# A change to a kernel

A Trainium2 kernel in raw Bass. Each change is traced through the code before it is run; then its result is given, and at the end why.

## The inputs

From the reference program:

~~~python
D_MODEL = 1024
BATCH = 1
SEQ = 256
DEPTH = 1
N_MIXERS = 2
EPS = 1e-6
ATT_Q_HEADS = 16
ATT_KV_HEADS = 4
ATT_GROUP = ATT_Q_HEADS // ATT_KV_HEADS
ATT_HEAD_DIM = 64
WINDOW = 128
ATT_BLOCK = 128
REL_BUCKETS = 32
REL_MAX_DIST = 128
RET_HEADS = 4
RET_QK_DIM = D_MODEL // RET_HEADS
RET_V_DIM = 2 * RET_QK_DIM
RET_CHUNK = 128
ROPE_BASE = 10000.0
FFN_HIDDEN = -(-8 * D_MODEL // (3 * 256)) * 256
DEPTH_2 = 2
GRID_W = 64
CTX_LEN = 256
LN_EPS = 1e-5
HEAD_DIM = 64
N_HEADS_A = D_MODEL // (2 * HEAD_DIM)
V_DIM = 2 * HEAD_DIM
QK_W = N_HEADS_A * 2 * HEAD_DIM
V_W = N_HEADS_A * V_DIM
ATTN_OUT = V_W
ATTN_SCALE = HEAD_DIM ** -0.5
Q_BLOCK = 128
ROPE_AXIS_PAIRS = HEAD_DIM // 4
CHUNK = 128
SGU_GROUPS = 4
SGU_W = D_MODEL // 2
SGU_GC = SGU_W // SGU_GROUPS
AB_IN = 2 * QK_W + V_W + 2 * SGU_W
AB_OUT = ATTN_OUT + SGU_W
AB_SPLITS = [QK_W, 2 * QK_W, 2 * QK_W + V_W, 2 * QK_W + V_W + SGU_W]
POOL_WINDOWS = (2, 4, 8, 16)
N_POOL_GROUPS = len(POOL_WINDOWS)
P_HEADS = 8
def setup_inputs(seed=0):
    out = dict(first_inputs(seed))
    for name, value in second_inputs(seed + 1).items():
        if name != "x":
            out[name + "_2"] = value
    return out
def setup_inputs(seed=0):
    import zlib
    import numpy as np
    out = dict(_drawn_inputs(seed))
    spreads = {}
    factors = {'att_sink': 64.0,
     'mix_norm_pre': 3.535,
     'mix_norm_post': 2.702,
     'ffn_norm_post': 3.246,
     'ada_b_2': 2.995,
     'diff_lam_2': 5.476,
     'diff_norm_g_2': 23.652,
     'sgu_ln_g_2': 22.225,
     'sgu_ln_b_2': 45.488,
     'sgu_b_2': 7.431,
     'pool_scale_2': 4.878}
    for name, (base, spread) in spreads.items():
        noise = np.random.default_rng([zlib.crc32(name.encode()), seed]).standard_normal(out[name].shape)
        drawn = base * np.exp(spread * noise) if base else spread * noise
        out[name] = __import__('jax').numpy.asarray(drawn.astype(out[name].dtype))
    for name, factor in factors.items():
        out[name] = (out[name] * factor).astype(out[name].dtype)
    return out
~~~

## The kernel

This version passes the check below. Parts that the changes do not touch are left out, as marked.

~~~python
from contextlib import ExitStack
import numpy as np
import concourse.bass as bass
from concourse import mybir
F32 = mybir.dt.float32
F32R = mybir.dt.float32r
U32 = mybir.dt.uint32
I32 = mybir.dt.int32
ALU = mybir.AluOpType
ACT = mybir.ActivationFunctionType
X = mybir.AxisListType.X
D = 1024
EPS = 1e-6
LN_EPS = 1e-5
ALPHA = 4.0 ** 0.25
HID = 2816
NEG = -1e30
QKV, WO, FI, FO, IN, AO, END = 0, 6, 10, 32, 43, 59, 65
QKV_ORDER = [0, 1, 4, 5, 2, 3]
WIN_ORDER = [0, 4, 8, 1, 5, 9, 2, 6, 10, 3, 7, 11, 14, 15, 12, 13]
AO_ORDER = [0, 1, 2, 4, 5, 3]
MOD_SLICE = [0, 1, 2, 3, 3, 4, 5, 6, 7, 8]
RING = list(range(2, 11)) + [13, 14, 15]
class Once:
    def __init__(self, e):
        self.e, self.seen = e, {}
    def wait_ge(self, sem, value):
        if self.seen.get(id(sem), 0) < value:
            self.e.wait_ge(sem, value)
            self.seen[id(sem)] = value
def vada(m):
    return m + 1 + min(max(m - 23, 0), 8)
def quarters(n):
    return 8 if IN <= n < AO and 4 <= WIN_ORDER[n - IN] < 12 else 4
def make_plan():
    plan = []
    P = lambda *t: plan.append(t)
    turn = [0]
    def bank(rot):
        turn[0] += 1
        return rot[turn[0] % len(rot)]
    def ada(*ms):
        for m in ms:
            P("lda", m)
            P("ada", m)
    def gemm(n, *banks):
        for q in range(quarters(n)):
            P("gq", n, q, *banks)
    def split(n):
        P("split", n, 0)
        P("split", n, 1)
    def mod(s, b):
        P("modp", s, b)
        P("mod", s, b)
    def xt(i, c, b):
        P("xp", i, c, b)
        P("xt", i, c, b)
        if c:
            P("xl", i, c - 1)
        if c == 7:
            P("xl", i, c)
    def row(w, h, b):
        if h == 0:
            P("rowv", w)
        else:
            P("rowp", w, h - 1, b)
            P("rowa", w, h - 1, b)
# ... lines 68 to 175 left out
            split(n + 2)
    ada(42)
    P("rms", 3)
    P("addn", 1)
    P("ring3")
    P("ldctx")
    P("lam")
    P("gn8")
    for c in range(8):
        xt(2, c, 4 + c % 4)
    split(IN + 1)
    def products():
        group, rope, pend = 0, 0, None
        for i in range(16):
            n, tile = IN + i, WIN_ORDER[i]
            for q in range(quarters(n)):
                b = 6 + group % 2
                P("gq", n, q, b)
                if q in (2, 5) and pend is not None:
                    P("rope2", *pend)
                    pend = None
                if q == 3:
                    P("evac", n, b, rope)
                    if tile < 8:
                        pend = (rope, tile)
                        rope += 1
                    group += 1
                elif q == 7:
                    P("evc", n, b)
                    group += 1
                if q == quarters(n) - 1:
                    P("ldw", n + 2)
                    split(n + 2)
                yield
    steps = iter(range(43, 72))
    mods = {47: 6, 55: 7, 63: 8, 71: 9}
    due = []
    def step(b):
        while due:
            mod(due.pop(), b)
        m = next(steps, None)
        if m is not None:
            ada(m)
            if m in mods:
                due.append(mods[m])
    g = products()
    for k in range(20):
        if k < 8:
            xt(3, k, k % 4)
        if k % 5 == 4:
            step(5)
        next(g)
    for n in range(16):
        for k in range(5):
            if k == 0:
                P("ds", n)
            elif k == 1 and n:
                P("dt", n - 1)
            elif k == 2 and n:
                P("do", n - 1)
                if n % 4 == 0:
                    P("hs", n // 4 - 1)
            elif k == 3:
                P("dn", n)
                if n >= 4 and n % 4 == 1:
                    P("hs2", n // 4 - 1)
            elif k == 4 and n >= 4 and n % 4 in (2, 3):
                h = 2 * (n // 4 - 1) + n % 4 - 2
                P("xp", 4, h, 4)
                P("xt", 4, h, 4)
                P("xl", 4, h)
            if k == 1 or k == 4 and n < 12 and n % 2:
                step(5)
            if n >= 14 and k == 3:
                P("gn", n - 14)
            if n in (6, 7, 8) and k == 2:
                row(2, n - 6, 5)
            if k or n < 12:
                next(g)
    for _ in g:
        pass
    P("gn", 2)
    P("gn", 3)
    def part(i):
        n = AO + i
        for q in range(4):
            P("gq", n, q)
            yield
        if i < 4:
            P("ldw", n + 2)
            split(n + 2)
    g = part(0)
    P("dt", 15)
    next(g)
    P("gate", 0, 1)
    next(g)
    P("do", 15)
    P("hs", 3)
    next(g)
    P("gate", 1, 0)
    next(g)
    next(g, None)
    P("hs2", 3)
    g = part(1)
    next(g)
    P("gate", 2, 1)
    next(g)
    P("gate", 3, 0)
    next(g)
    P("xp", 4, 6, 2)
    P("xt", 4, 6, 2)
    P("xl", 4, 6)
    next(g)
    P("xp", 4, 7, 3)
    P("xt", 4, 7, 3)
    P("xl", 4, 7)
    next(g, None)
    for w in (3, 4, 5):
        P("rowv", w)
        step(2)
        g = part(w - 1)
        next(g)
        row(w, 1, 0)
        next(g)
        row(w, 2, 1)
        for _ in g:
            pass
    step(2)
    P("fold", 0)
    P("sc", 0)
    for _ in part(5):
        pass
    high = (4, 5, 6)
    ready = set()
    def route(ly, t, h):
        P("rt", ly, t, h, 0)
        yield
        yield
        for piece in range(1, 6):
            P("rt", ly, t, h, piece)
            if piece == 5:
                ready.add((ly, t, h))
            yield
# ... lines 319 to 322 left out
        def chunk(i, lo, hi):
            b = bank(high)
            if hi - lo == 256:
                for k in (0, 4):
                    P("pq", ly, s4, i, lo, hi, k, k + 4, b)
                    yield
            else:
                P("pq", ly, s4, i, lo, hi, 0, 8, b)
            P("pqe", ly, s4, i, lo, hi, b)
            yield
# ... lines 333 to 351 left out
    def rowsteps(w, b):
        P("rowv", w)
        yield
        for q in range(2):
            P("rowp", w, q, b)
            yield
            P("rowa", w, q, b)
            yield
    def between(ly):
        for t in range(2):
            P("x", 2 * (2 * ly) + t)
            yield
        if ly == 0:
            P("cols")
            yield
            for w in (6, 7, 8):
                yield from rowsteps(w, 3)
        else:
            yield from rowsteps(9, 3)
        P("ldr", 2 * ly + 1)
    def others(ly):
        for s4 in range(4):
            yield from keys_part(ly, s4)
            yield from route(ly, 0, 2 * s4 + 1)
        yield from between(ly)
        for h in range(8):
            for _ in route(ly, 1, h):
                yield
                yield
    def behind_peer(t):
        P("brn", t)
        yield
        yield
        yield
        for half in range(2):
            P("btp", t, half)
            yield
            P("bte", t, half)
        yield
        P("x", 2 + t)
        yield
    def pool_in(t, s2, b):
        for q in range(2):
            P("pi", t, s2, q, b)
            yield
            yield
        P("pie", t, s2, b)
    def experts(ly, t, g):
        for j in range(128):
            while (ly, t, j // 16) not in ready:
                next(g)
            n = 256 * ly + 128 * t + j
            P("ga", n)
            P("dot", n)
            P("tail", n)
            next(g, None)
    def rest(ly, g):
        yield from g
        if ly == 0:
            P("ldp", 0)
            P("ldp", 1)
            yield from behind_peer(0)
            yield from pool_in(0, 0, 4)
        else:
            P("frn", 0)
            yield
            P("x", 6)
            P("out", 0)
    for ly in range(2):
        P("rn", ly, 0)
        P("tt", ly, 0)
        P("rn", ly, 1)
        P("ldq", ly, 0)
        P("ldq", ly, 1)
        P("ldk", ly)
        g = others(ly)
        while not {(ly, 0, 0), (ly, "h")} <= ready:
# ... lines 429 to 432 left out
        for _ in g:
# ... lines 434 to 482 left out
    def __init__(self):
        self.n = 0
    def up(self):
        self.n += 1
        return self.n
NAME = {"xp": 3, "xt": 3, "mod": 2, "modp": 2, "gq": 3, "evac": 2, "rowp": 3, "rowa": 3, "pi": 4, "pie": 3, "band": 2, "grp": 2,
        "btp": 3, "bte": 3, "pqe": 5, "gate": 2}
class Places:
    def __init__(self, plan):
        self.at, count = {}, {}
        self.bank, self.ev, self.rs, self.rn = {}, {}, {}, {}
# ... lines 494 to 496 left out
        ev = rs = rn = tp = ta = tv = pq = 0
# ... lines 498 to 548 left out
                self.last_pq[a[0], a[1]] = pq
            if kind == "pqe":
                ly, s4, i, lo, hi, b = a
                for t in range(lo // 128, hi // 128):
                    self.pqe_for[ly, t, 2 * s4 + i // 2] = count[kind]
        w = {t: IN + i for i, t in enumerate(WIN_ORDER)}
        self.ev_g, self.ev_u = self.ev[w[15]], self.ev[w[13]]
        self.keys, self.values = [self.evc[w[4 + p]] for p in range(4)], [self.evc[w[8 + p]] for p in range(4)]
    def __call__(self, *name):
        return self.at[name]
    @staticmethod
    def on_dve(kind, t, half):
        return half == 1 and t == (0 if kind == "tt" else 1)
def build(nc, I, out):
    ctx = ExitStack()
    with ctx:
        BASE = 16512
        plan = make_plan()
        nth = Places(plan)
        where = tenants(plan)
        def at(name, kb, shape, dt=F32):
            return nc.alloc_sbuf_tensor_at(name, shape, dt, offset=BASE + int(kb * 1024))
        small_at = [52 * 1024]
        def sb(name, shape, dt=F32):
            n = 4 * int(np.prod(shape[1:]))
            o = small_at[0]
            small_at[0] += (n + 31) // 32 * 32
            assert small_at[0] <= 60 * 1024
            return nc.alloc_sbuf_tensor_at(name, shape, dt, offset=BASE + o)
        def sem(name):
            return ctx.enter_context(nc.semaphore(name))
        XS = at("XS", 0, [128, 2, D])
        H = at("H", 8, [128, 2, D])
        R = [at(f"R{i}", 16 + 4 * i, [128, D]) for i in range(6)]
        CP = at("CP", 40, [128, 912])
        ident, cosT, sinT = CP[:, 0:128], CP[:, 128:384], CP[:, 384:640]
        rotM, iota, flip = CP[:, 640:768], CP[:, 768:784], CP[:, 784:912]
        ACC = at("ACC", 44, [128, 2048])
        junk = at("junk", 60, [128, 1024])[:, :]
        XH, XL = at("XH", 64, [128, 8, 256], F32R), at("XL", 72, [128, 8, 256], F32R)
        WH = [at(f"WH{i}", 104 + 16 * i, [128, 2048], F32R) for i in range(2)]
        WL = [at(f"WL{i}", 112 + 16 * i, [128, 2048], F32R) for i in range(2)]
        XT = at("XT", 204, [128, 3, 256])
        QT, KT, VV = at("QT", 136, [128, 8, 256]), at("KT", 144, [128, 2, 256]), at("VV", 146, [128, 2, 256])
        BE = at("BE", 148, [128, 16, 384])
        Pb = [at(f"P{i}", kb, [128, 2, 256]) for i, kb in enumerate((172, 174, 176, 178, 202))]
        PTb = [at(f"PT{i}", 180 + 2 * i, [128, 4, 128]) for i in range(2)]
        ZB = at("ZB", 184, [128, 5, 16])
        AOH, AOL = at("AOH", 8, [128, 8, 256], F32R), at("AOL", 194, [128, 8, 256], F32R)
        tabk, relb, tabs = at("tabk", 186, [32, 1024]), at("relb", 190, [32, 16]), at("tabs", 191, [16, 512])
        GH, GL = at("GH", 136, [128, 22, 256], F32R), at("GL", 158, [128, 22, 256], F32R)
        SIL = [at(f"SIL{i}", 180 + 2 * i, [128, 512]) for i in range(3)]
        ACX = at("ACX", 190, [128, 2048])
        CH, CL = at("CH", 136, [128, 8, 256], F32R), at("CL", 144, [128, 8, 256], F32R)
        K2, V2, Q2 = at("K2", 152, [128, 8, 512]), at("V2", 168, [128, 4, D]), at("Q2", 184, [128, 8, 256])
        uT, gv = at("uT", 192, [128, 4, 256]), at("gv", 196, [128, 2, 512])
        RO = [at(f"RO{i}", 200 + 2 * i, [128, 512]) for i in range(2)]
        GSH, GSL = at("GSH", 136, [128, 4, 256], F32R), at("GSL", 140, [128, 4, 256], F32R)
        Eb = [at(f"E{i}", 24 + 2 * i, [128, 512]) for i in range(6)]
        aTb = [at(f"AT{i}", 36 + 2 * i, [128, 512]) for i in range(2)]
        OB = [at(f"OB{i}", 60 + 2 * i, [128, 4, 128]) for i in range(2)]
# ... lines 610 to 614 left out
        HT = at("HT", 64, [128, 8, 256])
        PQ, KK = at("PQ", 104, [128, 16, 256]), at("KK", 120, [128, 16, 128])
        SCR = at("SCR", 200, [128, 1280])
# ... lines 618 to 620 left out
        WS = [at(f"W{i}", 80 + 8 * i, [128, 2048]) for i in range(3)] + [
# ... lines 622 to 624 left out
        SM = at("SM", 200, [128, 3, 128])
        ones, one8 = sb("ones", [128, 128]), sb("one8", [128, 8])
        zero8, gn8 = sb("zero8", [128, 8]), sb("gn8", [128, 8])
        C1, C2, C3 = sb("C1", [128, 128]), sb("C2", [128, 128]), sb("C3", [128, 128])
        CS = sb("CS", [128, 24])
        MC = [sb(f"MC{i}", [128, 48]) for i in range(3)]
        MX = sb("MX", [128, 16])
        G1c, G2c, G2c2 = sb("G1c", [128, 16]), sb("G2c", [128, 8]), sb("G2c2", [128, 16])
        GN, tiny = sb("GN", [128, 1]), sb("tiny", [128, 1])
        SZ = sb("SZ", [128, 16])
        bs, mv = sb("bs", [128, 2, 2, 6]), sb("mv", [128, 2, 2])
        st = sb("st", [128, 64])
        SK = sb("SK", [128, 16])
        TV, TI, TF = sb("TV", [128, 2, 16]), sb("TI", [128, 2, 16], U32), sb("TF", [128, 2, 16])
        BV, BI = sb("BV", [128, 16]), sb("BI", [128, 16], U32)
        BA, BAf, IA = sb("BA", [128, 32], U32), sb("BAf", [128, 32]), sb("IA", [128, 48])
        EI = [sb(f"EI{i}", [128, 128], I32) for i in range(2)]
        GT = [sb(f"GT{i}", [128, 128]) for i in range(2)]
        DOT, CF, CG = sb("DOT", [128, 128]), sb("CF", [128, 128]), sb("CG", [128, 128])
        mg = sb("mg", [128, 2])
        lam = st[:, 16:17]
        PS = ctx.enter_context(nc.psum_tensor("PS", [128, 8, 512], F32))
        tab_d = nc.dram_tensor("rel_tab", [16, 512], F32, kind="Internal")
# ... lines 648 to 653 left out
        def small_src(name):
            a = I[name]
            if name in ("ln_g_2", "ln_b_2"):
                a = a[0, 1:2, :]
            if len(a.shape) == 1:
                return a.rearrange("(a b) -> a b", b=128)
            return a.rearrange("r (a b) -> (r a) b", b=128)
        def spread(src):
            return src.partition_broadcast(128).rearrange("p a n -> p (a n)")
        def yb(t):
            return PS[:, 4 + 2 * t:6 + 2 * t, :].rearrange("p a b -> p (a b)")
        def fb(t):
            return PS[:, 2 * t:2 * t + 2, :].rearrange("p a b -> p (a b)")
        def two(b):
            return PS[:, b, :].rearrange("p (c n) -> p c n", c=2)
        def chunk(x, i, t):
            return x[:, i, t * 128:(t + 1) * 128]
        def heads(ap):
            return ap.rearrange("p (a b) -> p a b", a=8)
# ... lines 673 to 698 left out
        def slot(*name):
            k, n, _ = where[name]
            return WS[k], d_gath[k] if name[0] == "ga" else d_slot[k], 16 * (n + 1)
        def vacated(name):
            kind, *a = name
            if kind == "ldw":
                return v_lo, 2 * a[0] + 2
            if kind == "lda":
                return v_ada, vada(a[0])
            if kind == "ldq":
                return p_pq, nth.last_pq[a[0], a[1] // 2]
            if kind == "ga":
                return p_dg, a[0] + 1
            if a[0] < 4:
                return p_pi, nth("pi", 1, a[0] // 2, a[0] % 2)
            if a[0] < 6:
                return (p_band, 8) if a[0] == 4 else (p_grp, 8)
            return p_po, 1
        def last_in(k):
            return [name for name, place in where.items() if place[0] == k][-1]
        y_free = [vacated(last_in(11)), vacated(last_in(12))]
        ROWS = [(MC[0][:, 16:24], R[0], R[1][:, :], 0.0), (MC[0][:, 40:48], R[1], junk, 0.0),
# ... lines 721 to 724 left out
        XTS = [(H, XH, XL, G1c, MC[0]), (H, XH, XL, G2c, MC[0][:, 24:32]), (XS, XH, XL, G1c, MC[1]),
# ... lines 726 to 739 left out
        def in_kind(n):
            t = WIN_ORDER[n - IN]
            return "q" if t < 4 else "k" if t < 8 else "v" if t < 12 else "u" if t < 14 else "g"
        def slab(w, r0, c0):
            return w[r0:r0 + 512, c0:c0 + 512].rearrange("(k p) n -> p k n", p=128)
        def by_k(ap, k):
            return ap[:, :].rearrange("p (k n) -> p k n", k=k)
        def arena(ly):
            return (p_part, 65) if ly == 0 else (p_po, 1)
        def tt_done(name):
            return nth.tt_a[name], nth.tt_v[name]
        block = ctx.enter_context(nc.Block())
        @block.sync
        def _(e):
            w = Once(e)
            for kind, *a in plan:
# ... lines 756 to 792 left out
                            r0 = 256 * (i - 6)
                            e.dma_start(by_k(d, 2), I["pool_w_out_2"][0][r0:r0 + 256, :].rearrange(
                                "(k p) n -> p k n", p=128)).then_inc(d_slot[k], 16)
                elif kind == "ldctx":
                    w.wait_ge(v_add, 4)
                    e.dma_start(H[:, :, :], I["ctx_2"].rearrange("b (t p) d -> p (b t) d", p=128)).then_inc(d_ctx, 16)
                elif kind == "lam":
                    w.wait_ge(v_add, 4)
                    e.dma_start(lamb, I["diff_lam_2"].rearrange("a f d -> a (f d)").partition_broadcast(128)
                                .rearrange("p a n -> p (a n)")).then_inc(d_lam, 16)
                elif kind == "gn" and a[0] == 0:
                    w.wait_ge(p_xt, nth("xp", 3, 7))
                    e.dma_start(lnr[:, 0:512], spread(I["sgu_ln_g_2"][0:1, :])).then_inc(d_gn, 16)
                    e.dma_start(lnr[:, 512:1024], spread(I["sgu_ln_b_2"][0:1, :])).then_inc(d_gn, 16)
                    e.dma_start(H[:, 1, 512:1024], spread(I["sgu_b_2"].rearrange("a g n -> a (g n)"))).then_inc(d_gn, 16)
                    e.dma_start(wsT, I["k_sguT"].rearrange("g q p -> q g p")).then_inc(d_gn, 16)
                elif kind == "fold":
                    ly = a[0]
                    if ly == 0:
                        w.wait_ge(v_add, 4)
                        w.wait_ge(p_do, 16)
                        w.wait_ge(p_row, 12)
                    else:
                        w.wait_ge(v_x, 4)
                    e.dma_start(R[5][:, :], spread(I["ln_g_2"][ly, 0:1, :])).then_inc(d_r5, 16)
                    e.dma_start(R[1][:, :], spread(I["ln_b_2"][ly, 0:1, :])).then_inc(d_r1, 16)
                elif kind == "ldr":
                    ly = a[0] // 2
                    w.wait_ge(v_x, 4 * ly + 2)
                    e.dma_start(R[5][:, :], spread(I["ln_g_2"][ly, 1:2, :])).then_inc(d_r5, 16)
                    w.wait_ge(p_row, 18 if ly == 0 else 20)
                    e.dma_start(R[1][:, :], spread(I["ln_b_2"][ly, 1:2, :])).then_inc(d_r1, 16)
                elif kind == "ldk":
# ... lines 826 to 834 left out
        def _(e):
            w = Once(e)
            for kind, *a in plan:
# ... lines 838 to 865 left out
                elif kind == "gn8":
                    w.wait_ge(v_gn, 1)
                    w.wait_ge(g_init, 4)
                    e.tensor_scalar(gn8[:, :], zero8[:, :], GN[:, 0:1], None, ALU.add).then_inc(g_gn8, 1)
                elif kind == "ga":
                    n = a[0]
                    ly, t, j = n // 256, n // 128 % 2, n % 128
                    k, _, before = where["ga", n]
                    w.wait_ge(v_ei, nth("rt", ly, t, j // 16, 5))
                    if before:
                        w.wait_ge(*vacated(before))
                    w.wait_ge(*arena(ly))
                    e.indirect_dma_start(out=WS[k][:, :], out_offset=None, in_=I[f"k_uv{ly}"][:, :],
                                         in_offset=bass.IndirectOffsetOnAxis(ap=EI[t][:, j:j + 1], axis=0)).then_inc(
                        d_gath[k], 16)
        @block.scalar
        def _(e):
            w = Once(e)
            def act(o, i, f, **kw):
                return e.activation(o, i, f, **kw)
            def sqrt_of(z, n):
                w.wait_ge(v_ms, n)
                act(z, z, ACT.Sqrt).then_inc(a_rt, 1)
            for kind, *a in plan:
# ... lines 890 to 892 left out
                elif kind == "rms":
# ... lines 894 to 904 left out
                    if r == 3:
                        w.wait_ge(p_row, 4)
                    act(junk, XS[:, 0, :] if r % 2 == 0 else yb(0), ACT.Square,
                        accum_out=st[:, 2 * r:2 * r + 1]).then_inc(a_sq, 1)
# ... lines 909 to 913 left out
                elif kind == "split":
# ... lines 915 to 918 left out
                    if n >= 2:
                        w.wait_ge(p_part, n - 1)
                    act(WH[n % 2][:, z], d[:, z], ACT.Copy).then_inc(a_hi, 1)
                elif kind == "xt":
# ... lines 923 to 926 left out
                    if c % 2:
                        w.wait_ge(p_xt, nth("xp", i, c))
                        if i == 4:
                            w.wait_ge(g_gn8, 1)
# ... lines 931 to 934 left out
                        act(z, PS[:, b, 0:256], ACT.Identity, scale=scale[:, c:c + 1],
                            bias=bias[:, c:c + 1]).then_inc(a_xtm, 1)
                        w.wait_ge(a_xtm, nth.turned_by["xt", i, c])
                    else:
                        w.wait_ge(v_xtm, nth.turned_by["xt", i, c])
                    if i == 3:
                        w.wait_ge(v_add, 4)
                    act(dh[:, c, :], z, ACT.Copy).then_inc(a_xth, 1)
                elif kind == "evac":
                    n = a[0]
                    b = a[1] if len(a) > 1 else nth.bank[n]
                    if n < IN:
                        w.wait_ge(p_part, n + 1)
                    elif quarters(n) == 8:
                        w.wait_ge(p_x, nth.dual[n])
                    else:
                        w.wait_ge(p_part, n + 1)
                    if n < WO and QKV_ORDER[n] < 4:
                        for m in range(2):
                            o = QT[:, 2 * QKV_ORDER[n] + m, :].rearrange("p (t n) -> p t n", t=2)[:, :, ::-1]
                            q = act(o, PS[:, b, m * 256:(m + 1) * 256].rearrange("p (t n) -> p t n", t=2), ACT.Copy,
                                    scale=0.125)
                        q.then_inc(a_ev, 1)
                    elif n == 2:
                        act(KT[:, :, :], two(b), ACT.Copy).then_inc(a_ev, 1)
                    elif n == 3:
                        act(VV[:, :, :], two(b), ACT.Copy).then_inc(a_ev, 1)
                    elif n < FO:
                        g, half = (n - FI) // 2, (n - FI) % 2
                        z = SIL[g % 3]
                        if half == 0:
                            if g >= 3:
                                w.wait_ge(v_ffl, g - 2)
                            w.wait_ge(v_ao, 16)
                            act(z[:, :], PS[:, b, :], ACT.Silu).then_inc(a_ev, 1)
                        else:
                            w.wait_ge(v_ff, g + 1)
                            act(GH[:, 2 * g:2 * g + 2, :].rearrange("p a b -> p (a b)"), z[:, :], ACT.Copy).then_inc(
                                a_ff, 1)
                    else:
# ... lines 975 to 977 left out
                        if x in "qk":
                            i = a[2]
                            if i >= 2:
                                w.wait_ge(v_rope, i - 1)
                            act(RO[i % 2][:, :], PS[:, b, :], ACT.Copy).then_inc(a_ev, 1)
                        elif x == "v":
                            z = slice((tile - 8) * 256, (tile - 7) * 256)
                            act(V2[:, 2:4, z], two(b), ACT.Copy).then_inc(a_ev, 1)
                        elif x == "u":
                            h = 2 * (tile - 12)
                            act(uT[:, h:h + 2, :], two(b), ACT.Gelu_apprx_tanh).then_inc(a_ev, 1)
                        else:
                            z = slice((tile - 14) * 256, (tile - 13) * 256)
                            act(gv[:, :, z], two(b), ACT.Gelu_apprx_tanh).then_inc(a_ev, 1)
                elif kind == "evc":
                    n, b = a
                    tile = WIN_ORDER[n - IN]
                    w.wait_ge(p_part, n + 1)
                    if tile < 8:
                        h = 2 * (tile - 4)
                        act(K2[:, h:h + 2, 0:256], two(b), ACT.Copy).then_inc(a_ev, 1)
                    else:
                        z = slice((tile - 8) * 256, (tile - 7) * 256)
                        act(V2[:, 0:2, z], two(b), ACT.Copy).then_inc(a_ev, 1)
                elif kind == "as":
                    n = a[0]
# ... lines 1004 to 1021 left out
                elif kind == "rowv":
# ... lines 1023 to 1026 left out
                    else:
                        w.wait_ge(v_mod, 7 if r < 6 else 10)
                    if r == 1:
                        w.wait_ge(a_sq, 3)
                    elif r == 2:
                        w.wait_ge(v_lam, 1)
                    elif r == 6:
                        w.wait_ge(v_x, nth("x", 1))
                    elif r == 9:
                        w.wait_ge(v_x, nth("x", 5))
                    elif r:
                        w.wait_ge(p_row, 2 * r)
                    act(heads(via), col.unsqueeze(2).to_broadcast([128, 8, 128]), ACT.Identity,
                        bias=ones[:, 0:1] if plus else 0.0).then_inc(a_rv, 1)
                elif kind == "rowa":
                    r, q, b = a
                    w.wait_ge(p_row, 2 * r + q + 1)
                    if r == 1:
                        w.wait_ge(a_row, 2)
# ... lines 1046 to 1063 left out
                        act(RO[0][:, :], gv[:, t, :], ACT.Square, bias=st[:, 8 + t:9 + t],
                            accum_out=st[:, 10 + t:11 + t]).then_inc(a_gsq, 1)
                    sqrt_of(st[:, 10:12], nth.rs["gn", 1])
                elif kind == "gate":
                    g = a[0]
                    w.wait_ge(v_gx, g + 1)
                    w.wait_ge(p_part, AO)
                    act(GSH[:, g, :], XT[:, (nth.use["gate", g] - 1) % 3, :], ACT.Copy).then_inc(a_xth, 1)
                elif kind == "ds":
                    n = a[0]
                    z = st[:, 24 + 8 * (n % 3):32 + 8 * (n % 3)]
                    w.wait_ge(v_dm, n + 1)
                    if n < 3:
# ... lines 1077 to 1087 left out
                elif kind == "do":
                    n = a[0]
                    w.wait_ge(p_do, n + 1)
                    if n >= 8:
                        w.wait_ge(p_xt, nth("xp", 4, 2 * (n // 4) - 3))
                    else:
                        w.wait_ge(a_sq, 4)
# ... lines 1095 to 1105 left out
                elif kind in ("tt", "bte"):
                    ly, t = a if kind == "tt" else (None, a[0])
                    scale, bias = (G2c2[:, 0:8], G2c2[:, 8:16]) if kind == "tt" else (G1c, MC[2])
                    for half in range(2) if kind == "tt" else (a[1],):
# ... lines 1110 to 1112 left out
                        if kind == "tt":
                            w.wait_ge(v_sc, ly + 1)
                            if ly == 0:
                                w.wait_ge(p_part, 65)
                            else:
                                w.wait_ge(p_pi, 8)
# ... lines 1119 to 1161 left out
        def _(e):
            w = Once(e)
            own = Count()
            def rstd(z, n, eps, place):
                e.tensor_scalar(z, z, 1.0 / n, eps, ALU.mult, ALU.add).then_inc(v_ms, 1)
                w.wait_ge(a_rt, place)
                e.reciprocal(z, z).then_inc(v_rs, 1)
                w.wait_ge(v_rs, place)
            def res_norm(name, t, y, row):
                n = nth.rn[name]
                e.tensor_tensor(H[:, t, :], y, row[:, :], ALU.mult).then_inc(v_rb, 1)
                w.wait_ge(v_rb, n)
                if name == ("rn", 0, t):
                    w.wait_ge(p_xt, nth("xp", 2, 7))
                e.scalar_tensor_tensor(out=XS[:, t, :], in0=XS[:, t, :], scalar=ALPHA, in1=H[:, t, :],
                                       op0=ALU.mult, op1=ALU.add).then_inc(v_own, 1)
# ... lines 1178 to 1190 left out
            def affine(dst, src, grow, brow):
                e.tensor_tensor(dst, src, grow[:, :], ALU.mult).then_inc(v_own, 1)
                w.wait_ge(v_own, own.up())
                return e.tensor_tensor(dst, dst, brow[:, :], ALU.add)
            def low(dl, z, dh, u):
                w.wait_ge(a_xth, u + 1)
                e.tensor_tensor(dl, z, dh.bitcast(F32), ALU.subtract).then_inc(v_xtl, 1)
            for kind, *a in plan:
# ... lines 1199 to 1212 left out
                elif kind == "rms":
# ... lines 1214 to 1219 left out
                    else:
                        w.wait_ge(p_part, FI if r == 1 else IN)
                    e.bn_stats(bs[:, 1, 0, :], src[:, 0:512])
                    e.bn_stats(bs[:, 1, 1, :], src[:, 512:1024]).then_inc(v_own, 1)
# ... lines 1224 to 1238 left out
                elif kind == "ada":
# ... lines 1240 to 1244 left out
                    for x in range(2 if both else 1):
                        dst, col = (ACX, 16) if x else (ACC, 0 if m < 24 else 8)
                        sc = CS[:, col + m % 8:col + m % 8 + 1]
                        if m % 8 == 0:
                            if m:
                                w.wait_ge(p_mod, m // 8 + (1 if m > 24 else 0))
                            if m == 24:
                                w.wait_ge(p_part, FI)
                            e.tensor_scalar(dst[:, :], d[:, :], sc, None, ALU.mult).then_inc(v_ada, 1)
                        else:
# ... lines 1255 to 1257 left out
                elif kind == "mod":
                    s, b = a
                    i = MOD_SLICE[s]
                    w.wait_ge(p_mod, s + 1)
                    w.wait_ge(v_small, 1 if i < 3 else 3)
                    dst = MX[:, :] if s == 4 else MC[i // 3][:, i % 3 * 16:i % 3 * 16 + 16]
# ... lines 1264 to 1285 left out
                elif kind == "xt":
# ... lines 1287 to 1289 left out
                    if c % 2 == 0:
                        w.wait_ge(p_xt, nth("xp", i, c))
                        if i == 4:
                            w.wait_ge(g_gn8, 1)
# ... lines 1294 to 1305 left out
                elif kind == "evac":
                    n = a[0]
                    if FI <= n < FO and (n - FI) % 2:
                        g = (n - FI) // 2
                        b = nth.bank[n]
                        z = SIL[g % 3]
                        w.wait_ge(p_part, n + 1)
                        w.wait_ge(a_ev, nth.ev[n - 1])
                        e.tensor_tensor(z[:, :], z[:, :], PS[:, b, :], ALU.mult).then_inc(v_ff, 1)
                        h = GH[:, 2 * g:2 * g + 2, :].rearrange("p a b -> p (a b)")
# ... lines 1316 to 1355 left out
                elif kind == "addn":
                    r = a[0]
                    so = 2 + 4 * r
                    w.wait_ge(a_row, 2 + 2 * r)
                    w.wait_ge(p_xt, nth("xp", r, 7))
                    for t in range(2):
                        e.scalar_tensor_tensor(out=H[:, t, :], in0=yb(t), scalar=st[:, so + t:so + t + 1],
# ... lines 1363 to 1365 left out
                elif kind == "lam":
# ... lines 1367 to 1371 left out
                    w.wait_ge(a_lam, 1)
                    e.tensor_tensor(lam, st[:, 19:20], st[:, 18:19], ALU.subtract).then_inc(v_own, 1)
                    w.wait_ge(v_own, own.up())
                    e.tensor_scalar(lam, lam, -0.2, None, ALU.add).then_inc(v_lam, 1)
                    w.wait_ge(v_small, 2)
                    e.tensor_scalar(GN[:, :], C2[:, c_dn:c_dn + 1], 0.8, None, ALU.mult).then_inc(v_gn, 1)
# ... lines 1378 to 1388 left out
                elif kind == "gn":
                    i = a[0]
                    if i == 0:
                        w.wait_ge(a_ev, nth.ev_g)
                        for t in range(2):
                            q = e.tensor_reduce(st[:, 8 + t:9 + t], gv[:, t, :], X, ALU.add)
# ... lines 1395 to 1410 left out
                elif kind == "gate":
# ... lines 1412 to 1415 left out
                    w.wait_ge(v_xtl, u - 2)
                    for t in range(2):
                        q = e.tensor_tensor(x[:, t * 128:(t + 1) * 128], PS[:, b, t * 128:(t + 1) * 128], bsr[:, g, :],
                                            ALU.add)
                    q.then_inc(v_gb, 1)
                    w.wait_ge(v_gb, g + 1)
                    w.wait_ge(a_ev, nth.ev_u)
                    e.tensor_tensor(x, x, uT[:, g, :], ALU.mult).then_inc(v_gx, 1)
                    low(GSL[:, g, :], x, GSH[:, g, :], u)
                elif kind == "ds":
                    n = a[0]
                    z = st[:, 24 + 8 * (n % 3):32 + 8 * (n % 3)]
                    w.wait_ge(p_ds, n + 1)
# ... lines 1429 to 1480 left out
                elif kind == "sc":
                    ly = a[0]
                    M = MC[1 + ly]
# ... lines 1484 to 1515 left out
                elif kind in ("tt", "bte"):
                    t = a[1] if kind == "tt" else a[0]
                    for half in range(2) if kind == "tt" else (a[1],):
                        if not nth.on_dve(kind, t, half):
                            continue
                        if kind == "tt":
# ... lines 1522 to 1524 left out
                            if a[0] == 0:
                                w.wait_ge(p_part, 65)
                            else:
                                w.wait_ge(p_pi, 8)
# ... lines 1529 to 1554 left out
                elif kind == "cols":
                    M = MC[2]
# ... lines 1557 to 1648 left out
        def _(e):
            w = Once(e)
            free = {b: [] for b in range(8)}
            def take(b):
                for s, n in free[b]:
                    w.wait_ge(s, n)
            def mm3(o, lh, ll, rh, rl, first, last):
                e.matmul(o, lh, rh, start=first, stop=False)
                e.matmul(o, lh, rl, start=False, stop=False)
                return e.matmul(o, ll, rh, start=False, stop=last)
            def turned(i, k):
                w.wait_ge(a_xth, nth.use["xt", i, k])
                w.wait_ge(v_xtl, nth.use["xt", i, k])
            def split_half(n, i):
                w.wait_ge(a_hi, 2 * n + i + 1)
                w.wait_ge(v_lo, 2 * n + i + 1)
            def to_t(n, i, b, q):
                h, l = WH[n % 2], WL[n % 2]
                xh, xl = XTS[i][1:3]
                m = q // 2
                for k in range(4 * (q % 2), 4 * (q % 2) + 4):
                    turned(i, k)
                    split_half(n, k // 4)
                    z = slice(k * 256 + m * 128, k * 256 + m * 128 + 128)
                    p = mm3(PS[:, b, m * 256:(m + 1) * 256], h[:, z], l[:, z], xh[:, k, :], xl[:, k, :], k == 0, k == 7)
                return p
            def to_n(n, i, b, q):
                h, l = WH[n % 2], WL[n % 2]
                xh, xl = XTS[i][1:3]
                t = q // 2
                for k in range(4 * (q % 2), 4 * (q % 2) + 4):
                    turned(i, k)
                    split_half(n, k // 4)
                    z = slice(k * 256, k * 256 + 256)
                    p = mm3(PS[:, b, t * 256:(t + 1) * 256], chunk(xh, k, t), chunk(xl, k, t), h[:, z], l[:, z], k == 0,
                            k == 7)
                return p
            def out_part(n, i, r, nk, x, q):
# ... lines 1687 to 1701 left out
                return p
            def both(xh, xl):
                return lambda i, t: (chunk(xh, i, t), chunk(xl, i, t))
            def xin(i, t):
                if i < 8:
                    turned(4, i)
                    return chunk(XTS[4][1], i, t), chunk(XTS[4][2], i, t)
                w.wait_ge(a_xth, nth.use["gate", i - 8])
                w.wait_ge(v_xtl, nth.use["gate", i - 8])
                return chunk(GSH, i - 8, t), chunk(GSL, i - 8, t)
            for kind, *a in plan:
# ... lines 1713 to 1818 left out
                elif kind == "ao":
                    n = a[0]
                    s2, i, t = units[n]
                    PT = PTb[n % 2]
# ... lines 1823 to 1859 left out
                elif kind == "dt":
                    n = a[0]
                    E = Eb[2 * (n % 3)]
# ... lines 1863 to 2037 left out
def tiled(w):
    n = w.shape[1] // 256
    return np.ascontiguousarray(w.reshape(8, 128, n, 256).transpose(2, 1, 0, 3).reshape(n, 128, 2048))
_INS = ["x", "c", "rel_bias", "att_sink", "ada_w", "ada_b", "mix_norm_pre", "mix_norm_post",
# ... lines 2042 to 2044 left out
def kernel(**inputs):
# ... lines 2046 to 2067 left out
    aps = {n: nc.dram_tensor("in_" + n, a.shape, _mybir.dt.from_np(a.dtype), kind="ExternalInput").ap()
           for n, a in arrays.items()}
    out = nc.dram_tensor("out_0", (1, 256, 1024), _mybir.dt.float32, kind="ExternalOutput").ap()
# ... lines 2071 to 2074 left out
~~~

## The check

Each version is built for the chip and then run in the instruction-level simulator with its race detector on. The run must end, and the outputs must be finite and agree with the reference within bounds. A version can fail by a data race, a semaphore race, a deadlock, NaN or inf, wrong values, a read of memory that it has not written, or a refusal by the build. The simulator fills memory that was never written with NaN and refuses most reads of bytes that still belong to an earlier tile.

## Change 1, to the kernel above

~~~diff
--- before.py
+++ after.py
@@ -17,8 +17,8 @@
 NEG = -1e30
 QKV, WO, FI, FO, IN, AO, END = 0, 6, 10, 32, 43, 59, 65
 QKV_ORDER = [0, 1, 4, 5, 2, 3]
-WIN_ORDER = [0, 4, 8, 1, 5, 9, 2, 6, 10, 3, 7, 11, 14, 15, 12, 13]
-AO_ORDER = [0, 1, 2, 4, 5, 3]
+WIN_ORDER = [0, 4, 8, 1, 5, 9, 14, 2, 6, 10, 15, 3, 7, 11, 12, 13]
+AO_ORDER = [0, 1, 4, 5, 2, 3]
 MOD_SLICE = [0, 1, 2, 3, 3, 4, 5, 6, 7, 8]
 RING = list(range(2, 11)) + [13, 14, 15]
 class Once:
@@ -179,8 +179,7 @@
     P("addn", 1)
     P("ring3")
     P("ldctx")
-    P("lam")
-    P("gn8")
+    P("ldlam")
     for c in range(8):
         xt(2, c, 4 + c % 4)
     split(IN + 1)
@@ -208,7 +207,7 @@
                     split(n + 2)
                 yield
     steps = iter(range(43, 72))
-    mods = {47: 6, 55: 7, 63: 8, 71: 9}
+    mods = {47: 6, 55: 7, 63: 8}
     due = []
     def step(b):
         while due:
@@ -218,93 +217,85 @@
             ada(m)
             if m in mods:
                 due.append(mods[m])
-    g = products()
-    for k in range(20):
-        if k < 8:
-            xt(3, k, k % 4)
-        if k % 5 == 4:
-            step(5)
-        next(g)
-    for n in range(16):
-        for k in range(5):
-            if k == 0:
-                P("ds", n)
-            elif k == 1 and n:
-                P("dt", n - 1)
-            elif k == 2 and n:
-                P("do", n - 1)
-                if n % 4 == 0:
-                    P("hs", n // 4 - 1)
-            elif k == 3:
-                P("dn", n)
-                if n >= 4 and n % 4 == 1:
-                    P("hs2", n // 4 - 1)
-            elif k == 4 and n >= 4 and n % 4 in (2, 3):
-                h = 2 * (n // 4 - 1) + n % 4 - 2
-                P("xp", 4, h, 4)
-                P("xt", 4, h, 4)
-                P("xl", 4, h)
-            if k == 1 or k == 4 and n < 12 and n % 2:
-                step(5)
-            if n >= 14 and k == 3:
-                P("gn", n - 14)
-            if n in (6, 7, 8) and k == 2:
-                row(2, n - 6, 5)
-            if k or n < 12:
-                next(g)
-    for _ in g:
-        pass
-    P("gn", 2)
-    P("gn", 3)
+    def turn_head(h, b):
+        P("xp", 4, h, b)
+        P("xt", 4, h, b)
+        P("xl", 4, h)
     def part(i):
         n = AO + i
         for q in range(4):
             P("gq", n, q)
             yield
-        if i < 4:
-            P("ldw", n + 2)
-            split(n + 2)
-    g = part(0)
+            if q == 3 and i < 4:
+                P("ldw", n + 2)
+                split(n + 2)
+    def fillers():
+        yield from products()
+        for i in range(5):
+            yield from part(i)
+    g = fillers()
+    for k in range(20):
+        if k < 8:
+            xt(3, k, k % 4)
+        if k == 8:
+            P("lam")
+            P("gn8")
+        if k % 5 == 4:
+            step(5)
+        next(g)
+    norms = {9: 0, 10: 1, 11: 2, 12: 3}
+    gates = {(13, 0): 0, (13, 4): 1, (14, 2): 2, (14, 4): 3}
+    for n in range(16):
+        for k in range(6):
+            if k == 0 and n:
+                P("dt", n - 1)
+                if n >= 4 and n % 4 == 1:
+                    P("hs2", n // 4 - 1)
+            elif k == 1:
+                P("ds", n)
+            elif k == 3 and n:
+                P("do", n - 1)
+                if n % 4 == 0:
+                    P("hs", n // 4 - 1)
+            elif k == 4:
+                P("dn", n)
+            elif k == 5:
+                if n >= 4 and n % 4 in (1, 2):
+                    turn_head(2 * (n // 4 - 1) + n % 4 - 1, 4 if n < 13 else 3)
+                if n in norms:
+                    P("gn", norms[n])
+            if k == 2 or k == 5 and n % 2:
+                step(5 if n < 13 else 2)
+            if n in (6, 7, 8) and k == 2:
+                row(2, n - 6, 5)
+            if (n, k) in gates:
+                P("gate", gates[n, k], 2)
+            if k < 5 or n >= 4:
+                next(g)
     P("dt", 15)
     next(g)
-    P("gate", 0, 1)
-    next(g)
+    step(0)
     P("do", 15)
     P("hs", 3)
     next(g)
-    P("gate", 1, 0)
+    P("rowv", 3)
+    row(3, 1, 0)
     next(g)
-    next(g, None)
+    row(3, 2, 1)
     P("hs2", 3)
-    g = part(1)
+    P("rowv", 4)
     next(g)
-    P("gate", 2, 1)
-    next(g)
-    P("gate", 3, 0)
-    next(g)
-    P("xp", 4, 6, 2)
-    P("xt", 4, 6, 2)
-    P("xl", 4, 6)
-    next(g)
-    P("xp", 4, 7, 3)
-    P("xt", 4, 7, 3)
-    P("xl", 4, 7)
-    next(g, None)
-    for w in (3, 4, 5):
-        P("rowv", w)
-        step(2)
-        g = part(w - 1)
-        next(g)
-        row(w, 1, 0)
-        next(g)
-        row(w, 2, 1)
-        for _ in g:
-            pass
-    step(2)
+    turn_head(6, 2)
+    row(4, 1, 0)
+    turn_head(7, 3)
+    row(4, 2, 1)
     P("fold", 0)
     P("sc", 0)
+    for _ in g:
+        pass
     for _ in part(5):
         pass
+    P("modp", 9, 0)
     high = (4, 5, 6)
     ready = set()
     def route(ly, t, h):
@@ -364,7 +355,7 @@
         if ly == 0:
             P("cols")
             yield
-            for w in (6, 7, 8):
+            for w in (5, 6, 7, 8):
                 yield from rowsteps(w, 3)
         else:
             yield from rowsteps(9, 3)
@@ -419,6 +410,8 @@
             P("out", 0)
     for ly in range(2):
         P("rn", ly, 0)
+        if ly == 0:
+            P("mod", 9, 0)
         P("tt", ly, 0)
         P("rn", ly, 1)
         P("ldq", ly, 0)
@@ -796,7 +789,7 @@
                 elif kind == "ldctx":
                     w.wait_ge(v_add, 4)
                     e.dma_start(H[:, :, :], I["ctx_2"].rearrange("b (t p) d -> p (b t) d", p=128)).then_inc(d_ctx, 16)
-                elif kind == "lam":
+                elif kind == "ldlam":
                     w.wait_ge(v_add, 4)
                     e.dma_start(lamb, I["diff_lam_2"].rearrange("a f d -> a (f d)").partition_broadcast(128)
                                 .rearrange("p a n -> p (a n)")).then_inc(d_lam, 16)
@@ -811,7 +804,7 @@
                     if ly == 0:
                         w.wait_ge(v_add, 4)
                         w.wait_ge(p_do, 16)
-                        w.wait_ge(p_row, 12)
+                        w.wait_ge(p_row, 10)
                     else:
                         w.wait_ge(v_x, 4)
                     e.dma_start(R[5][:, :], spread(I["ln_g_2"][ly, 0:1, :])).then_inc(d_r5, 16)
@@ -875,6 +868,7 @@
                     if before:
                         w.wait_ge(*vacated(before))
                     w.wait_ge(*arena(ly))
+                    w.wait_ge(p_mod, 10)
                     e.indirect_dma_start(out=WS[k][:, :], out_offset=None, in_=I[f"k_uv{ly}"][:, :],
                                          in_offset=bass.IndirectOffsetOnAxis(ap=EI[t][:, j:j + 1], axis=0)).then_inc(
                         d_gath[k], 16)
@@ -1030,7 +1024,7 @@
                         w.wait_ge(a_sq, 3)
                     elif r == 2:
                         w.wait_ge(v_lam, 1)
-                    elif r == 6:
+                    elif r == 5:
                         w.wait_ge(v_x, nth("x", 1))
                     elif r == 9:
                         w.wait_ge(v_x, nth("x", 5))
@@ -1067,7 +1061,7 @@
                 elif kind == "gate":
                     g = a[0]
                     w.wait_ge(v_gx, g + 1)
-                    w.wait_ge(p_part, AO)
+                    w.wait_ge(p_part, IN + 14)
                     act(GSH[:, g, :], XT[:, (nth.use["gate", g] - 1) % 3, :], ACT.Copy).then_inc(a_xth, 1)
                 elif kind == "ds":
                     n = a[0]
~~~

### Trace

1. The diff, in order.
 - `WIN_ORDER`, `AO_ORDER`: the order of the input and output weight tiles; this shifts `nth.ev` and `ev_g`.
 - `ldlam` is split from `lam`: the DMA to `lamb` stays early, while the compute of `lam` and `gn8` moves to k == 8.
 - `mods` loses 71: 9. `modp 9` follows `part(5)` in bank 0, and `mod 9` follows `rn 0 0`.
 - `fillers` joins products and five parts. The main loop has six steps per n, with `gn` at n = 9..12, gates at (13,0), (13,4), (14,2), (14,4) in bank 2, and heads in bank 4 or 3.
 - The tail: rows 3 and 4, heads 6 and 7, then `fold`. Row 5 goes into `between`.
 - Sync: `ldlam`; `fold` waits `p_row` 10 in place of 12.
 - GpSimd: `ga` gains a wait on `p_mod` 10.
 - Scalar: the `v_x` wait moves from row 6 to row 5, and `gate` waits `p_part` IN + 14 in place of AO.

2. Lengths of the product tiles. `quarters` gives 8 for tiles 4..11 and 4 for the rest. In the new order the running totals are: tile 0 at 4, 4 at 12, 8 at 20, 1 at 24, 5 at 32, 9 at 40, 14 at 44, 2 at 48, 6 at 56, 10 at 64, 15 at 68, 3 at 72, 7 at 80, 11 at 88, 12 at 92, 13 at 96. `P("evac", n, b, rope)` is emitted in the q == 3 step of a tile, so tile 13's evac comes with trip 96 of the generator and tile 15's with trip 68.

3. Ada count. `range(43, 72)` holds 29 values. Calls: k = 4, 9, 14, 19 give 4; k == 2 gives 16; k == 5 with odd n gives 8; `step(0)` gives 1. That is 29, so ada 71 is in the plan before `modp 9`. Ada 48 waits `p_mod` 7 on DVE. Its step first pops `mod(6)`, whose modp is the seventh, so the wait has its producer ahead. Ada 56 and 64 wait 8 and 9, after `mod(7)` and `mod(8)` in the same way. This closes.

4. `lam`. Does a reader come before it? `rowv 2` waits `v_lam` 1 and stands at (6,2); `lam` stands at k == 8 of the first loop. Head turns with i == 4 wait `g_gn8` 1 and first occur at (5,5). Both producers are earlier in the plan.

5. The `gn` steps. `gn 0` at (9,5) waits `a_ev` for `ev_g`, tile 15. Trips emitted by the end of n = 8: 20 in the first loop, 4 × 5 for n = 0..3 because of `if k < 5 or n >= 4`, and 5 × 6 for n = 4..8, which is 70. Trip 68 carries that evac, so the scalar engine has it ahead. Closed by the count.

6. Gate 0, at (13,0): the CH reuse. GSH is 136..140 KiB and GSL 140..144, both over CH at 136..144. The last 8-quarter tile is 11, index 13, finished at trip 88. Scalar waits `p_part` IN + 14, which counts it, and by (13,0) 94 trips have been emitted (70 + 4 × 6). This wait can be met.

7. Gate 0: its other wait. DVE does `w.wait_ge(a_ev, nth.ev_u)` before `e.tensor_tensor(x, x, uT[:, g, :], ALU.mult).then_inc(v_gx, 1)`. `ev_u` is `self.ev[w[13]]`, the evac of tile 13, index 15. Is that evac ahead of gate 0 on the scalar queue? Its trip is 96. At (13,0) the code first emits `dt 12`, then `P("gate", 0, 2)`, and only then calls `next(g)`. That call is trip 95, and the call at (13,1) is trip 96. So evac of tile 13 stands behind gate 0 in the plan.

8. Can anything else raise `a_ev` that far? In the printed lines its increments are on scalar, under `evac` and `evc`. The last evc is tile 11's, so the u evac of tile 13 is the last of the product increments. The attention and output parts after it show no such increment. `Once` skips a wait only when the same or a larger value was already awaited, and no printed earlier DVE wait needs the final u value; `gn` needs only `ev_g`.

9. Scalar side at gate 0: `w.wait_ge(v_gx, g + 1)`, that is, `v_gx` ≥ 1. Only the DVE multiply of gate 0 gives that first increment. Scalar walks `for kind, *a in plan`, and a wait in its stream holds everything later in it; the Trainium skill's architecture page gives each engine its own instruction stream and program counter, with semaphores as the only synchronisation. So scalar stands at gate 0 until DVE multiplies, and DVE stands before the multiply until scalar performs a later evac. The cycle is closed and does not depend on timing.

10. Was it so before? There `for _ in g: pass` emptied products before `gn 2` and all gates, so the u evac was always ahead. The move to (13,0) is two trips too early. Gate 1 at (13,4) would have come after trip 96.

11. Can the unseen end of `make_plan` reorder items? That part is left out; the emission order printed is taken as it stands. A reordering common to all engines would have to move the evac ahead of gate 0 to help, and no printed line does so.

12. The remaining places. `do 8` at (9,3) waits `nth("xp", 4, 1)`, head 1 at (6,5); `do 12` at (13,3) waits head 3 at (10,5); both are earlier. `fold` waits `p_row` 10, and rows 0..4 give two each before it, so R[1] is freed for those rows. Row 5 now waits `v_x` for x 1 before its via is written; its ROWS entry is left out. `ldr` waits `p_row` 18, met by row 8.

13. `mod 9` in bank 0: DVE waits `p_mod` 10, and `modp 9` precedes it on PE. Whether bank 0 is retaken before the read depends on left-out `free` lists. `ga` waiting on `p_mod` 10 has its producer well ahead, and orders the gathers after the last modulation product.

14. Weighing: the cycle between scalar and DVE at gate 0 follows from printed lines and trip counts on every schedule. The bank 0 question is only open and lies later. The forecast is that the run stops at n = 13 with scalar waiting on `v_gx` 1 and DVE on `a_ev`, a deadlock.

Verdict before the run: it deadlocks (chance of passing: 6 in 100).

### Result

The version deadlocked.

~~~text
DeadlockException: Deadlock detected!
simulate(): machine quiescent with 33 timeline(s) still parked — deadlock:
  core 0 I-16184: parked on SemWait { wait: SyncWait { sync_type: semaphore, id: 177, ant_name: Some("a_ev"), wait_mode: sem_ge_imm, wait_value: Some(41), wait_reg: None }, receive_overhead_ns: 29 }
  core 0 I-3455: parked on SemWait { wait: SyncWait { sync_type: semaphore, id: 229, ant_name: Some("v_gx"), wait_mode: sem_ge_imm, wait_value: Some(1), wait_reg: None }, receive_overhead_ns: 8 }
[cut]
~~~

## Trying a fix

Steps 7 to 9 found it. DVE waits `a_ev` 41, which is `ev_u` (6 + 11 + 16 + 8 evacuations, tile 13's last); scalar waits `v_gx` 1 at gate 0. The cut hides the rest. Gate 0 at (13, 0) must follow trip 96; (13, 2) is the first place that does.

~~~diff
--- before.py
+++ after.py
@@ -245,5 +245,5 @@
         next(g)
     norms = {9: 0, 10: 1, 11: 2, 12: 3}
-    gates = {(13, 0): 0, (13, 4): 1, (14, 2): 2, (14, 4): 3}
+    gates = {(13, 2): 0, (13, 4): 1, (14, 2): 2, (14, 4): 3}
     for n in range(16):
         for k in range(6):
~~~

Trips 95 and 96 are now emitted at (13, 0) and (13, 1), so tile 13's evac precedes gate 0 on scalar and the wait for 41 can be met. Gate 0 still precedes gate 1, head 4 and the part that reads it, which starts at trip 105. The risk is bank 2 beside `ds 13`, whose left-out lines set its banks, and a fault in the tail, row 5 or `mod 9` that the deadlock hid. Chance of passing: 70 in 100.

The patched version passed the check.

The run confirms the gate order and, for this simulator, the tail, row 5 and `mod 9` that the forecast left open; the patched version was not run on a chip. The patch cures the fault and gives up only two steps of gate 0's earlier place. `uT[:, 0:2, :]` is written by tile 12 at trip 92, so for gates 0 and 1 the DVE wait on `nth.ev_u` is another place to mend; gates 2 and 3 read what tile 13 writes and need it as it stands.

## Why change 1 failed

The rule is that an instruction which raises a semaphore must not stand in its engine's stream behind a wait that needs that same increment, directly or through another engine. It follows from the in-order walk of one plan by every engine. Before the change `for _ in g: pass` emptied the products ahead of every gate. The Trainium skill's PSUM page calls the ScalarE and VectorE queues strict FIFO, so a chip would hang too (not run).

The trace in hindsight. Steps 2, 5, 6, 7 and 9 decided it, and they hold: the trip count placed the evac behind gate 0, and both engines blocked in order. The message fits step 8 as well. The patched version keeps the row 5 move, the bank 0 use by `modp 9`, which steps 12 and 13 left open, and the `ga` wait, so the simulator accepts them there; that settles nothing about the chip. Steps 11, 12 and 13 rested partly on left-out lines and said so. The trace named no second fault, and the run showed none.

To carry over. When work is moved earlier in a plan shared by several in-order engines, count the position of each instruction that raises a semaphore the moved work waits on, and check whether one wait covers a later tile than the data it reads.
